# A change to a kernel

A Trainium2 kernel in raw Bass. Each change is traced through the code before it is run; then its result is given, and at the end why.

## The inputs

From the reference program:

~~~python
D_MODEL = 1024
BATCH = 1
SEQ = 512
DEPTH = 1
DEC_BATCH = 8
DEC_SEQ = 1
PAST_LEN = 2048
PAGE_SIZE = 128
HEAD_DIM = 64
N_HEADS = 8
N_KV_HEADS = 2
GROUP = N_HEADS // N_KV_HEADS
ATTN_WIDTH = N_HEADS * HEAD_DIM
KV_WIDTH = N_KV_HEADS * HEAD_DIM
POOL_WIDTH = D_MODEL - ATTN_WIDTH
POOL_WINDOWS = (2, 4, 8, 16)
POOL_GROUP = POOL_WIDTH // len(POOL_WINDOWS)
POOL_BUF = max(POOL_WINDOWS) - 1
IN_WIDTH = ATTN_WIDTH + 2 * KV_WIDTH + POOL_WIDTH
WINDOW = 128
ATTN_BLOCK = 128
N_BUCKETS = 32
MAX_EXACT = 16
REL_MAX_DIST = 128
N_EXPERTS = 32
TOP_K = 4
D_FF = D_MODEL
SWIGLU_LIMIT = 7.0
SWIGLU_ALPHA = 1.702
MOE_BLOCK = 128
EPS = 1e-6
NEG_INF = -1e30
kernel_name = "hybrid_swa_pool_moe_adaln_step"
_drawn_inputs = setup_inputs
def setup_inputs(seed: int = 0) -> dict:
    key = jax.random.key(seed)
    ks = jax.random.split(key, 26)
    def nrm(k, shape, scale):
        return jax.random.normal(k, shape, jnp.float32) * scale
    W_BUF = min(WINDOW, PAST_LEN)
    D = D_MODEL
    return {
        'x_prompt': nrm(ks[0], (BATCH, SEQ, D), 1.0),
        'x_sample': nrm(ks[1], (DEC_BATCH, DEC_SEQ, D), 1.0),
        'cache_k': nrm(ks[2], (DEPTH, DEC_BATCH, W_BUF, N_KV_HEADS, HEAD_DIM), 1.0),
        'cache_v': nrm(ks[3], (DEPTH, DEC_BATCH, W_BUF, N_KV_HEADS, HEAD_DIM), 1.0),
        'state_pool': nrm(ks[4], (DEPTH, DEC_BATCH, POOL_BUF, POOL_WIDTH), 1.0),
        'c_prompt': nrm(ks[5], (BATCH, D), 1.0),
        'c_sample': nrm(ks[6], (DEC_BATCH, D), 1.0),
        'rel_bias': nrm(ks[7], (N_BUCKETS, N_HEADS), 0.5),
        'norm_mix': 1.0 + nrm(ks[8], (DEPTH, D), 0.1),
        'w_ada': nrm(ks[9], (DEPTH, D, 6 * D), D ** -0.5),
        'b_ada': nrm(ks[10], (DEPTH, 6 * D), 0.02),
        'w_in': nrm(ks[11], (DEPTH, D, IN_WIDTH), D ** -0.5),
        'q_norm': 1.0 + nrm(ks[12], (DEPTH, HEAD_DIM), 0.1),
        'k_norm': 1.0 + nrm(ks[13], (DEPTH, HEAD_DIM), 0.1),
        'sinks': nrm(ks[14], (DEPTH, N_HEADS), 1.0),
        'w_pool': nrm(ks[15], (DEPTH, len(POOL_WINDOWS), POOL_GROUP, POOL_GROUP), POOL_GROUP ** -0.5),
        'pool_scale': 0.5 + nrm(ks[16], (DEPTH, POOL_WIDTH), 0.1),
        'w_out': nrm(ks[17], (DEPTH, D, D), D ** -0.5),
        'norm_ffn': 1.0 + nrm(ks[18], (DEPTH, D), 0.1),
        'w_router': nrm(ks[19], (DEPTH, D, N_EXPERTS), D ** -0.5),
        'b_router': nrm(ks[20], (DEPTH, N_EXPERTS), 0.01),
        'w1': nrm(ks[21], (DEPTH, N_EXPERTS, D, 2 * D_FF), D ** -0.5),
        'b1': nrm(ks[22], (DEPTH, N_EXPERTS, 2 * D_FF), 0.01),
        'w2': nrm(ks[23], (DEPTH, N_EXPERTS, D_FF, D), D_FF ** -0.5),
        'b2': nrm(ks[24], (DEPTH, N_EXPERTS, D), 0.01),
    }
def setup_inputs(seed=0):
    import zlib
    import numpy as np
    out = dict(_drawn_inputs(seed))
    spreads = {}
    factors = {'b1': 8.0, 'b2': 8.0}
    for name, (base, spread) in spreads.items():
        noise = np.random.default_rng([zlib.crc32(name.encode()), seed]).standard_normal(out[name].shape)
        drawn = base * np.exp(spread * noise) if base else spread * noise
        out[name] = __import__('jax').numpy.asarray(drawn.astype(out[name].dtype))
    for name, factor in factors.items():
        out[name] = (out[name] * factor).astype(out[name].dtype)
    return out
~~~

## The kernel

This version passes the check below. Parts that the changes do not touch are left out, as marked.

~~~python
from contextlib import ExitStack
import numpy as np
import concourse.bass as bass
from concourse import mybir
from concourse.alu_op_type import AluOpType as ALU
ACT = mybir.ActivationFunctionType
AX_X = mybir.AxisListType.X
F32, F32R, BF16, I32, U32 = (mybir.dt.float32, mybir.dt.float32r, mybir.dt.bfloat16, mybir.dt.int32,
                             mybir.dt.uint32)
P = 128
D = 1024
SEQ, NS = 512, 8
# ... lines 13 to 18 left out
NE, TOPK, DFF = 32, 4, 1024
LIMIT, ALPHA, EPS, NEG = 7.0, 1.702, 1e-6, -1e30
TP = SEQ // P
TT = TP + 1
ROWS = [P] * TP + [NS]
TURN = [0, 1, 2, TP, 3]
KC = D // P
# ... lines 26 to 28 left out
RING = 13
ADA_SLOTS, ADA_MORE = 3, 3
ORDER = "CCBBCBDDADDBBCCDADCBDDADCBCBCBDD"
PINNED = 2
SPLIT = "AB"
CAP = {"A": 256, "B": 128, "C": 64, "D": 32}
ROWS_PER = {"A": 1, "B": 1, "C": 2, "D": 4}
# ... lines 36 to 38 left out
EXTRAS = 24
FAR = 4096
C_KEY, C_RANK, C_NO, C_SLOT = 0, NE, 2 * NE, 3 * NE
N_ROWS = 3 * NE + 256
assert len(ORDER) == NE and ORDER[:PINNED] == "CC"
def counted(per_pass):
    total = [0]
    for p in range(NE):
        total.append(total[-1] + per_pass[p])
    return total
HB = counted([HALVES[c] for c in ORDER])
SB = counted([HALVES[c] if c in SPLIT else 0 for c in ORDER])
BB = counted([2 if c == "A" else 1 for c in ORDER])
# ... lines 52 to 65 left out
for after, unit in zip(FREED, LOADS[RING:]):
    SLOT[unit] = SLOT[after]
ALL_USED = NE * UNITS
SPLIT_UNITS = [unit for unit in pe_order() if ORDER[unit[0]] in SPLIT]
NTH = {unit: n for n, unit in enumerate(SPLIT_UNITS)}
HI = 4
def unit_dmas(p, u):
    return 2 if u < W1_UNITS and ORDER[p] == "A" else 1
def arrivals():
    total, at = [0] * RING, {}
    for unit in LOADS:
        total[SLOT[unit]] += 16 * unit_dmas(*unit)
# ... lines 78 to 83 stand in the diff
    return o["y_prompt"][0, t * P:(t + 1) * P, :] if t < TP else o["y_sample"].rearrange("b t d -> (b t) d")
class Record:
    pass
def build(nc, i, o):
    m = Record()
    m.i, m.o = i, o
    with ExitStack() as ctx:
        def sem(name):
            return ctx.enter_context(nc.semaphore(name))
        m.sem = sem
# ... lines 94 to 97 left out
        def at(name, shape, dt, offset):
            return nc.alloc_sbuf_tensor_at(name, shape, dt, offset=offset)
# ... lines 100 to 138 left out
        def ot(name, shape, dt=F32):
            t = at(name, shape, dt, over[0])
            over[0] += (int(np.prod(shape[1:])) * size[dt] + 31) // 32 * 32
            assert over[0] <= kept_end
            return t
        raw0 = (kept_end + 63) // 64 * 64
        SLOT_B = 2048 * 4
# ... lines 146 to 155 left out
        m.sp = at("sp", [NS * BUF, PW], F32, s3 + 2048)
# ... lines 157 to 167 left out
        m.zero = at("zero", [P, D], F32, H0 + 37120)
# ... lines 169 to 231 left out
        e_at = [raw0 + RING * SLOT_B]
        def et(name, shape, dt=F32):
            t = at(name, shape, dt, e_at[0])
            e_at[0] += (int(np.prod(shape[1:])) * size[dt] + 31) // 32 * 32
            return t
# ... lines 237 to 239 left out
        m.ost = et("ost", [P, D])
        m.bt = et("bt", [16, BIAS_BUFS, 512], F32R)
        e_at[0] = max(e_at[0], H0 + 45696)
        m.sel = et("sel_sb", [16, 5, P], F32R)
        m.sel_row = et("sel_row", [12, 6], F32R)
        m.rows = et("rows_sb", [P, N_ROWS])
        m.offs = et("offs_sb", [P, 3])
        assert e_at[0] <= r0
        x0 = e_at[0]
# ... lines 249 to 253 left out
        hi0, xTl0, aTl0 = raw0 + RING * SLOT_B, x0 + 3 * KC * P * 4, aT0 + 2 * KC * P * 4
# ... lines 255 to 264 left out
        m.slot_raw = ot("slot_raw", [P, 2])
        m.slot_tok = ot("slot_tok", [P, 6, 2], I32)
        m.slot_gate = ot("slot_gate", [P, 6, 2])
# ... lines 268 to 270 left out
        m.part = ot("part", [P, NE])
        m.nov = ot("nov", [P, NE])
        m.ends = ot("ends", [P, NE])
        m.starts = ot("starts", [P, NE])
        m.zero_e = ot("zero_e", [P, NE])
        m.ex = ot("ex", [P, NE])
        m.base = ot("base", [P, EXTRAS])
        m.eid = ot("eid", [P, NE + EXTRAS + 1], I32)
        m.warm = ot("warm", [P, 1])
# ... lines 280 to 289 stand in the diff
        m.yd = dram("yd", [TOK, D], F32)
        m.skew = dram("skew", [NH, P * LINE], F32)
        m.modd = dram("modd", [4, 9, D], F32)
        m.bd = dram("bd", [NE, 12, 512], F32R)
        m.bd_32 = dram("bd_32", [NE, 16, 512], F32R)
        m.raw_in = [sem(f"raw_in{u}") for u in range(RING)]
        m.early_in = sem("early_in")
        m.x1_out, m.x1_last = sem("x1_out"), sem("x1_last")
# ... lines 298 to 301 left out
def head(nc, m):
    i, o, bank, sem = m.i, m.o, m.bank, m.sem
# ... lines 304 to 328 left out
    s.zero_out = signal("zero_out")
# ... lines 330 to 451 left out
    def tok(t):
        return slice(t * P, t * P + ROWS[t])
# ... lines 454 to 473 left out
    with nc.Block() as block:
        @block.sync
        def _(sp):
            sp.dma_start(m.crow[0:NS, :], i["c_sample"]).then_inc(s.c_in, 16)
            sp.dma_start(m.crow[NS:NS + 1, :], i["c_prompt"]).then_inc(s.c_in, 16)
            def load_x(t):
                src = i["x_prompt"][0, tok(t), :] if t < TP else i["x_sample"].rearrange("b t d -> (b t) d")
                sp.dma_start(m.xs[0:ROWS[t], t, :], src).then_inc(x_in[t], 16)
            def load_ada(n):
                c, half = n // 2, n % 2
# ... lines 484 to 489 left out
            def store_mod(k):
                sp.wait_ge(s.mr_ready, 2 * k + 6)
                sp.dma_start(m.modd[k], m.late_rows[:, k * D:(k + 1) * D]).then_inc(s.mod_out, 16)
# ... lines 493 to 520 left out
            def load_bc(k, dst):
                sp.dma_start(dst[:], m.modd[k, NS:NS + 1, :].to_broadcast([P, D])).then_inc(s.bc_in, 16)
# ... lines 523 to 541 left out
            def store_rows(t):
                n = TURN.index(t)
                sp.wait_ge(s.h2_ready, n + 1)
                sp.dma_start(m.h2d[tok(t), :], m.h2[0:ROWS[t], n % 2, :]).then_inc(h2_free[n % 2], 16)
                sp.dma_start(y_rows(o, t), m.xs[0:ROWS[t], t, :]).then_inc(m.x1_out, 16)
# ... lines 547 to 554 left out
            sp.wait_ge(m.x1_out, 3 * 16)
# ... lines 556 to 561 left out
        def _(gp):
# ... lines 563 to 578 left out
            gp.memset(m.zero[:], 0.0).then_inc(s.zeros_ready, 1)
# ... lines 580 to 583 left out
            for t in range(TT):
                gp.memset(m.found[:, :, t, 1], float(P * t - FAR)).then_inc(s.zeros_ready, 1)
# ... lines 586 to 590 left out
            for dst, src in ((m.sinks_bc[:], i["sinks"].to_broadcast([P, NH])),
                             (m.br_bc[:], i["b_router"].to_broadcast([P, NE])),
                             (m.rec[:].rearrange("p g c -> p (g c)"),
                              i["rec"].rearrange("g c -> (g c)").unsqueeze(0).to_broadcast([P, 4 * (BUF + 1)])),
# ... lines 595 to 602 stand in the diff
            gp.wait_ge(s.line_ready, NH)
            gp.dma_start(m.skew.rearrange("h (p n) -> p h n", n=LINE), m.line[:]).then_inc(s.skew_out, 16)
# ... lines 605 to 612 left out
            rows = m.bd.rearrange("e (s l) c -> e s l c", l=2)
            gp.dma_start(rows[:, :, 0, :], m.bb_hi[:].rearrange("e (s c) -> e s c", c=512)).then_inc(s.bb_out, 16)
            gp.dma_start(rows[:, :, 1, :], m.bb_lo[:].rearrange("e (s c) -> e s c", c=512)).then_inc(s.bb_out, 16)
            for l, part in enumerate((m.bb_hi, m.bb_lo)):
                up, down = part[:, 0:2 * D], part[:, 2 * D:3 * D].rearrange("e (q c) -> e q c", c=256)
                of = m.bd_32.rearrange("e (a q l) c -> e a l q c", a=2, l=2)[:, :, l]
                for sec in range(2):
                    cols = slice(256 * sec, 256 * sec + 256)
                    gp.dma_start(of[:, 0, :, cols], up[:, D * sec:D * sec + D].rearrange("e (q c) -> e q c", c=256)
                                 ).then_inc(s.bb_out, 16)
                    gp.dma_start(of[:, 1, :, cols], down).then_inc(s.bb_out, 16)
# ... lines 624 to 639 left out
            for g, w in enumerate(WINDOWS):
# ... lines 641 to 643 left out
                while step < w:
# ... lines 645 to 650 left out
                    gp.tensor_tensor(dst[:, lo_:], src[:, lo_:], src[:, lo_ - step:BUF + SEQ - step],
                                     ALU.add).then_inc(s.pool_step, 1)
# ... lines 653 to 655 left out
                gp.tensor_scalar(src[:, 2 * BUF + 1:], src[:, 2 * BUF + 1:], 1.0 / w, None,
                                 ALU.mult).then_inc(s.pool_step, 1)
                gp.wait_ge(s.pool_step, n + 1)
                gp.tensor_tensor(src[:, BUF:2 * BUF + 1], src[:, BUF:2 * BUF + 1], m.rec[:, g, :],
                                 ALU.mult).then_inc(s.pool_step, 1)
# ... lines 661 to 690 left out
            gp.dma_start(m.rows[:], i["rows"].to_broadcast([P, N_ROWS])).then_inc(s.rows_in, 16)
            gp.dma_start(m.offs[:], i["offs"]).then_inc(s.rows_in, 16)
# ... lines 693 to 695 left out
            for v, dst in ((0, m.gm_s), (2, m.g2_s), (1, m.s2_s)):
                gp.dma_start(dst[:], m.modd[v, 0:NS, :]).then_inc(s.bcs_in, 16)
# ... lines 698 to 703 left out
            for n, t in enumerate(TURN[:3]):
# ... lines 705 to 709 left out
                gate_step(gp.tensor_tensor(ge, ge, m.mask[0:R, t, :], ALU.mult))
                gate_step(gp.tensor_tensor(ge, ge, m.gsum[0:R, t:t + 1].to_broadcast([R, NE]), ALU.mult))
                gate_step(gp.tensor_copy(g1, ge))
                gate_step(gp.tensor_tensor(ge, ge, g1, ALU.subtract))
                gate_step(gp.tensor_copy(g2, ge))
# ... lines 715 to 721 stand in the diff
            for r, name, n in ((0, "norm_mix", 8), (8, "pool_scale", 4)):
                act.dma_start(m.vrow[r:r + n, :], i[name][0].rearrange("(a b) -> a b", b=P)).then_inc(s.vecs_in, 16)
# ... lines 724 to 726 left out
            def norm_x(t):
                R = ROWS[t]
# ... lines 729 to 755 left out
            nc.scalar.copy(m.bb_hi[:], m.bb[:]).then_inc(s.bb_hi_done, 1)
# ... lines 757 to 763 stand in the diff
                act.wait_ge(s.bb_out, BB_ALL)
# ... lines 765 to 851 left out
            def take_h2T(t):
                n = TURN.index(t)
                for half in range(2):
                    act.wait_ge(s.h2_tr, 2 * n + half + 1)
# ... lines 856 to 860 left out
            def store_rows(t):
                n = TURN.index(t)
                act.wait_ge(s.h2_ready, n + 1)
                act.dma_start(m.h2d[tok(t), :], m.h2[0:ROWS[t], n % 2, :]).then_inc(h2_free[n % 2], 16)
                act.dma_start(y_rows(o, t), m.xs[0:ROWS[t], t, :]).then_inc(m.x1_last, 16)
# ... lines 866 to 904 left out
        def _(v):
# ... lines 906 to 958 left out
            for k in range(KC):
                v.tensor_scalar(m.hT[:, k, 0:SEQ], m.hT[:, k, 0:SEQ], m.g1T[:, k, 8:9], m.modT[:, k, 8:9],
                                ALU.mult, ALU.add).then_inc(s.h_ready, 1)
# ... lines 962 to 966 left out
            v.tensor_tensor(m.hT[:, :, SEQ:TOK], m.hT[:, :, SEQ:TOK], m.modT[:, 0:8, 0:NS],
                            ALU.add).then_inc(s.h_ready, 1)
# ... lines 969 to 972 left out
            def take_kT(t):
                v.wait_ge(s.qk_tr, t + 1)
                v.tensor_copy(m.kT[:, :, tok(t)], bank[1][:, 0:2 * P].rearrange("p (k n) -> p k n", k=2)
                              [:, :, 0:ROWS[t]]).then_inc(s.kT_ready, 1)
            for t in range(TT):
# ... lines 978 to 983 left out
                v.tensor_reduce(m.hss[0:R, :], m.sq[0:R, :].rearrange("p (h d) -> p h d", d=HD), AX_X,
                                ALU.add).then_inc(s.hss_ready, 1)
# ... lines 986 to 994 left out
                v.tensor_tensor(keys, zk[0:R, 0:KVW].rearrange("p (g d) -> p g d", d=HD),
                                m.hrs[0:R, NH:].unsqueeze(2).to_broadcast([R, NKV, HD]), ALU.mult).then_inc(s.kn_raw, 1)
# ... lines 997 to 1000 left out
                v.tensor_tensor(keys, keys, m.kn_bc[0:R, :].unsqueeze(1).to_broadcast([R, NKV, HD]),
                                ALU.mult).then_inc(s.kn_raw, 1)
# ... lines 1003 to 1021 left out
            def scores(t):
# ... lines 1023 to 1025 left out
                for j in range(4):
# ... lines 1027 to 1031 left out
                    v.scalar_tensor_tensor(m.Pb[t % 2][:, heads, c0:],
                                           bank[4 + j][:].rearrange("p (a n) -> p a n", a=2)[:, :, c0:],
                                           HD ** -0.5, m.bias[:, heads, c0:], ALU.mult,
                                           ALU.add).then_inc(s.sc_used, 1)
# ... lines 1036 to 1048 left out
            def normed(t):
# ... lines 1050 to 1056 left out
                v.tensor_tensor(m.attn[:].rearrange("p (h d) -> p h d", d=HD),
                                bank[3][:].rearrange("p (h d) -> p h d", d=HD),
                                m.rden[:].unsqueeze(2).to_broadcast([P, NH, HD]), ALU.mult).then_inc(s.attn_ready, 1)
# ... lines 1060 to 1073 left out
            for half in range(2):
                v.wait_ge(s.kc_tr, half + 1)
                v.tensor_copy(m.KcT[:, 4 * half:4 * half + 4, :].rearrange("p k n -> p (k n)"),
                              bank[(6, 1)[half]][:]).then_inc(s.kcT_ready, 1)
            v.wait_ge(s.qT_ready, TT)
            for g in range(NKV):
                for q in range(GROUP):
                    src = 64 * (q % 2)
                    v.tensor_copy(m.qsT[64 * g:64 * g + 64, g, :, q],
                                  m.qT[src:src + 64, 2 * g + q // 2, SEQ:TOK]).then_inc(s.qs_ready, 1)
            v.wait_ge(s.ur_tr, 1)
            v.tensor_copy(m.ulast[:], bank[0][0:BUF, :]).then_inc(s.ur_ready, 1)
            def sample_softmax():
# ... lines 1087 to 1093 left out
                v.tensor_scalar(m.s64[:, 1:2], m.s64[:, 0:1], -1.0, None, ALU.mult).then_inc(s.s_step, 1)
# ... lines 1095 to 1098 left out
                v.tensor_scalar(m.P64[:], m.P64[:], m.s64[:, 4:5], None, ALU.mult).then_inc(s.s_norm, 1)
# ... lines 1100 to 1108 left out
            def route(t):
                R, n = ROWS[t], TURN.index(t)
                v.wait_ge(s.rt_ready, n + 1)
                v.tensor_tensor(m.logits[0:R, t, :], bank[2][0:R, 0:NE], m.br_bc[0:R, :],
                                ALU.add).then_inc(s.logit_ready, 1)
# ... lines 1114 to 1117 left out
                v.tensor_scalar(m.gmax[0:R, t:t + 1], m.v8[0:R, t, 0:1], -1.0, None, ALU.mult).then_inc(s.gate_in, 1)
                step(v.tensor_tensor(m.ohk[0:R, t], m.iota_e[0:R, :].unsqueeze(1).to_broadcast([R, TOPK, NE]),
                                     m.idx[0:R, t, :].unsqueeze(2).to_broadcast([R, TOPK, NE]), ALU.is_equal))
                with nc.allow_low_precision("counts up to 1"):
                    v.tensor_reduce(m.mask[0:R, t, :], m.ohk[0:R, t].rearrange("p k e -> p e k"), AX_X,
                                    ALU.add).then_inc(s.mask_ready, 1)
            def place():
                v.wait_ge(s.pos_ready, 1)
                v.tensor_tensor(m.posm[:].rearrange("p e t -> p t e"),
                                bank[3][:, 0:TT * NE].rearrange("p (t e) -> p t e", e=NE), m.mask[:],
                                ALU.mult).then_inc(s.dest_ready, 1)
# ... lines 1129 to 1132 left out
            def mixed(t):
# ... lines 1134 to 1147 left out
                v.tensor_tensor(m.xs[0:R, t, :], m.xs[0:R, t, :], m.h2[0:R, n % 2, :], ALU.add).then_inc(s.x1_ready, 1)
# ... lines 1149 to 1153 left out
                v.tensor_tensor(m.h2[0:R, n % 2, :], m.h2[0:R, n % 2, :], s2[0:R, :], ALU.add).then_inc(s.h2_ready, 1)
# ... lines 1155 to 1182 left out
        def _(pe):
# ... lines 1184 to 1192 left out
            def ada(n):
                c, half = n // 2, n % 2
# ... lines 1195 to 1203 left out
            def turn_x(t):
                R = ROWS[t]
                pe.wait_ge(s.xn_ready, t + 1)
                for half in range(2):
                    if t:
                        pe.wait_ge((s.xT_act, s.xT_dve)[half], t)
# ... lines 1210 to 1306 left out
            def score(t, banks=range(4)):
# ... lines 1308 to 1310 left out
                for j in banks:
# ... lines 1312 to 1320 left out
                    half = slice(64 * odd, 64 * odd + 64)
# ... lines 1322 to 1509 left out
def experts(nc, m):
    bank, i, o = m.bank, m.i, m.o
    sem = m.sem
    unit_used, gu_free = sem("unit_used"), sem("gu_free")
    gmin_ready, silu_ready, act_ready = sem("gmin_ready"), sem("silu_ready"), sem("act_ready")
# ... lines 1515 to 1521 stand in the diff
    bias_in = [sem(f"b12_in{n}") for n in range(BIAS_BUFS)]
    bias_used, out_ev, scat_done = sem("b12_used"), sem("out_ev"), sem("scat_done")
    xg_init, warmed = sem("xg_init"), sem("warmed")
# ... lines 1525 to 1532 stand in the diff
        return slice(t * P, t * P + ROWS[t])
    def by_64(rows):
        return rows.rearrange("t (a c) -> (t a) c", c=P)
    def blocks(c):
        return 2 if c == "A" else 1
    def extras(eng, body):
        extra = eng.value_load(m.eid[0:1, NE + EXTRAS:NE + EXTRAS + 1], min_val=0, max_val=EXTRAS)
        with eng.Fori(0, EXTRAS // 4) as four:
            with eng.If(four * 4 < extra):
                with eng.Fori(0, 4) as q:
                    with eng.If(four * 4 + q < extra):
                        body(four * 4 + q)
        return extra
# ... lines 1546 to 1554 left out
    def out_banks(c, b):
        if c == "A" and b:
            return bank[2][:], bank[3][:]
        if c in "AB":
            return bank[4][:], bank[5][:]
        return (bank[4][:] if c == "C" else bank[4][:, 0:256],)
    def out_rows(p, b):
        c = ORDER[p]
        if p == NE - 1:
            return m.gu[:, 1, 0:D // ROWS_PER[c]]
# ... lines 1565 to 1570 stand in the diff
            return KC * b + 4 * j, 4
        return (4 * h, 4) if c in "BC" else (0, 2)
    def x_place(c, g):
        return (4 * g, 4) if c in "ABC" else (0, 2)
    with nc.Block() as block:
        @block.sync
        def _(sp):
            m.load_unit(sp, 1, *EARLY[1])
            sp.wait_ge(m.x1_last, 2 * 16)
# ... lines 1580 to 1582 left out
            for n in range(UNITS + 1, len(LOADS)):
# ... lines 1584 to 1588 left out
                if n >= RING:
                    sp.wait_ge(unit_used, USED[FREED[n - RING]])
                m.load_unit(sp, e[p], p, u)
            def load_extra(x):
                ex = sp.value_load(m.eid[0:1, ds(x + NE)], min_val=0, max_val=NE - 1)
                for u in range(UNITS):
# ... lines 1595 to 1627 stand in the diff
                             ).then_inc(bias_in[buf], 16)
            def bias(p):
# ... lines 1630 to 1633 left out
            def copy_columns(e, buf):
                gp.tensor_copy(m.pcol[:, buf, :], m.posm[:, ds(e), :].rearrange("p e t -> p (e t)")).then_inc(pc_ready, 1)
# ... lines 1636 to 1645 left out
            def gather(p):
                if p >= NE:
                    return
                n = ROWS_PER[ORDER[p]]
# ... lines 1650 to 1652 left out
                for b in range(blocks(ORDER[p])):
                    gp.indirect_dma_start(m.xg[p % 2][:, b, 0:D // n], None, h2d_of[n],
# ... lines 1655 to 1669 stand in the diff
            gp.wait_ge(xg_init, 1)
            gather(0)
# ... lines 1672 to 1676 left out
            bias(1)
            gp.wait_ge(eid_ready, 1)
# ... lines 1679 to 1684 stand in the diff
                if p >= 2:
                    scatter(p - 2)
                pick_static(p + 4)
                gather(p + 2)
            def one(x):
                e = gp.value_load(m.eid[0:1, ds(x + NE)], min_val=0, max_val=NE - 1)
                gp.wait_ge(bias_used, x + NE)
                gp.sem_inc(gathers, 1)
# ... lines 1693 to 1698 left out
                gp.sem_inc(gathers, 1)
                gp.indirect_dma_start(m.xg[0][:, 0, :], None, m.h2d,
                                      bass.IndirectOffsetOnAxis(ap=m.slot_tok[:, 0, 0:1], axis=0),
# ... lines 1702 to 1717 stand in the diff
                k, n = x_place(c, g)
                to = (m.xTh if split else m.xT)[buf]
                act.wait_ge(tx_tr, before + g + 1)
                nc.scalar.copy(to[:, k:k + n, :].rearrange("p k n -> p (k n)"), bank[6][:, 0:n * P]).then_inc(x_ev, 1)
            def take_act(c, h, before, split):
                k, n = act_place(c, h)
                to = m.aTh if split else m.aT
                act.wait_ge(ta_tr, before + h + 1)
                nc.scalar.activation(to[:, k:k + n, :].rearrange("p k n -> p (k n)"), bank[7][:, 0:n * P],
                                     ACT.Copy, scale=1.0 / ALPHA).then_inc(a_ev, 1)
            def swish(c, h, before):
                gate = gate_up(c, h)[2]
                act.wait_ge(gmin_ready, before + h + 1)
                nc.scalar.activation(gate, gate, ACT.Silu, scale=ALPHA).then_inc(silu_ready, 1)
            def gated(p):
                if p < 0:
                    return
                c = ORDER[p]
                act.wait_ge(unit_used, USED[p, UNITS - 1])
# ... lines 1737 to 1743 stand in the diff
                        done = nc.scalar.activation(out_rows(p, b)[:, n * w:(n + 1) * w], src, ACT.Copy,
                                                    scale=m.slot_gate[:, p % 6, b:b + 1])
                    done.then_inc(out_ev, 1)
# ... lines 1747 to 1760 left out
            def static_x(p, g):
                if p < NE and g < HALVES[ORDER[p]]:
                    take_x(ORDER[p], g, p % 2, HB[p], ORDER[p] in SPLIT)
            def last_act(p, n):
                if p >= 0:
                    c = ORDER[p]
                    h = (2 if c == "A" else 0) + n
                    if h < HALVES[c]:
                        take_act(c, h, HB[p], c in SPLIT)
# ... lines 1770 to 1775 stand in the diff
                    high_to(USED[p, 0] + 2)
# ... lines 1777 to 1809 left out
            def one(x):
                for g in range(2):
                    take_x("B", g, 0, x * 2 + HB[NE], False)
                for h in range(2):
                    swish("B", h, x * 2 + HB[NE])
                for h in range(2):
# ... lines 1816 to 1821 stand in the diff
                done.then_inc(out_ev, 1)
            act.wait_ge(extra_ready, 1)
            extras(act, one)
        @block.vector
        def _(v):
# ... lines 1827 to 1852 left out
            def indices(p):
# ... lines 1854 to 1856 left out
                n, b = ROWS_PER[c], blocks(c)
# ... lines 1858 to 1863 stand in the diff
                v.tensor_reduce(m.slot_raw[:, 0:b], found[:, :, 0:2], AX_X, ALU.add).then_inc(idx_step, 1)
                if count > 1:
                    v.tensor_reduce(m.slot_gate[:, buf, 0:b], found[:, :, 2:5], AX_X, ALU.add)
# ... lines 1867 to 1872 stand in the diff
                v.tensor_scalar(gate, g, LIMIT, None, ALU.min).then_inc(gmin_ready, 1)
                v.wait_ge(ta_tr, before + first)
                v.tensor_scalar(up, u, LIMIT, -LIMIT, ALU.min, ALU.max).then_inc(gu_free, 1)
            def glu(c, h, before):
                _, _, gate, up = gate_up(c, h)
                v.wait_ge(gu_free, before + h + 1)
                v.wait_ge(silu_ready, before + h + 1)
                v.scalar_tensor_tensor(up, up, 1.0, gate, ALU.add, ALU.mult).then_inc(act_ready, 1)
            def swiglu(p, first, place):
                c = ORDER[p]
                v.wait_ge(unit_used, place)
                if p >= 2 and ORDER[p - 2] == "A" and c in "AB":
                    v.wait_ge(scat_done, 16 * BB[p - 1])
# ... lines 1886 to 1896 left out
            def low_to(place):
                while low_count[0] < len(SPLIT_UNITS) and USED[SPLIT_UNITS[low_count[0]]] <= place:
                    n = low_count[0]
                    slot = SLOT[SPLIT_UNITS[n]]
                    for h in range(2):
                        half = slice(h * D, (h + 1) * D)
# ... lines 1903 to 1906 left out
            def low_x(p, g):
                if p < NE and ORDER[p] in SPLIT and g < HALVES[ORDER[p]]:
# ... lines 1909 to 1913 left out
            def low_act(p, h):
# ... lines 1915 to 1923 stand in the diff
                both = [P, NE, NE]
                step(v.scalar_tensor_tensor(m.key[:], m.cnt[:], float(NE), row(C_KEY, NE), ALU.mult, ALU.add))
                step(v.tensor_tensor(m.cmp[:], m.key[:].unsqueeze(1).to_broadcast(both),
                                     m.key[:].unsqueeze(2).to_broadcast(both), ALU.is_gt))
                step(v.tensor_reduce(m.rank[:], m.cmp[:], AX_X, ALU.add))
                step(v.tensor_tensor(m.cmp[:], m.rank[:].unsqueeze(1).to_broadcast(both),
                                     row(C_RANK, NE).unsqueeze(2).to_broadcast(both), ALU.is_equal))
                step(v.tensor_tensor(m.cmp[:], m.cmp[:], row(C_NO, NE).unsqueeze(1).to_broadcast(both), ALU.mult))
# ... lines 1932 to 1975 left out
            v.tensor_reduce(m.slot_gate[:, 0, 0:1], bank[6][:, 8:11].unsqueeze(1), AX_X, ALU.add).then_inc(gates_ready, 1)
# ... lines 1977 to 1983 left out
            for p in range(NE):
# ... lines 1985 to 1990 stand in the diff
                    low_to(USED[p, 2] + 1)
# ... lines 1992 to 2000 left out
                    low_to(USED[p, 7] + 1)
# ... lines 2002 to 2007 stand in the diff
                low_to(USED[p, 3] + 1)
# ... lines 2009 to 2016 left out
                if p == ORDER.index("A") - 2:
                    extra_passes()
# ... lines 2019 to 2024 stand in the diff
                                       row(C_SLOT, P).unsqueeze(1).to_broadcast([P, TT, P]), ALU.subtract,
# ... lines 2026 to 2031 stand in the diff
                    limit("B", h, x * 2 + HB[NE], 0)
                for h in range(2):
# ... lines 2034 to 2047 stand in the diff
            def mm(out, lhsT, rhs, start=False, stop=False):
                return nc.tensor.matmul(out, lhsT, rhs, start=start, stop=stop, skip_group_check=True)
            def find(c, table, w=5):
                for b in range(blocks(c)):
# ... lines 2052 to 2078 left out
            def turn_act(c, h, before, lows):
                k, n = act_place(c, h)
                up = gate_up(c, h)[3]
                pe.wait_ge(act_ready, before + h + 1)
                pe.wait_ge(a_ev, before + h)
# ... lines 2084 to 2184 left out
            def down(p):
# ... lines 2186 to 2188 left out
                if p:
                    pe.wait_ge(out_ev, BB[p])
# ... lines 2191 to 2217 left out
            for p in range(NE):
# ... lines 2219 to 2222 left out
                if p >= 2 and ORDER[p - 2] == "A" and c in "AB":
                    pe.wait_ge(out_ev, BB[p - 1])
# ... lines 2225 to 2262 left out
            def one(x):
# ... lines 2264 to 2274 left out
                pe.wait_ge(out_ev, x + BB[NE])
# ... lines 2276 to 2296 left out
def constants():
# ... lines 2298 to 2308 left out
    rows = np.zeros((1, N_ROWS), np.float32)
# ... lines 2310 to 2316 left out
    offs = np.zeros((P, 3), np.float32)
# ... lines 2318 to 2322 left out
        for half in range(2):
# ... lines 2324 to 2346 left out
~~~

## The check

Each version is built for the chip and then run in the instruction-level simulator with its race detector on. The run must end, and the outputs must be finite and agree with the reference within bounds. A version can fail by a data race, a semaphore race, a deadlock, NaN or inf, wrong values, a read of memory that it has not written, or a refusal by the build. The simulator fills memory that was never written with NaN and refuses most reads of bytes that still belong to an earlier tile.

## Change 1, to the kernel above

~~~diff
--- before.py
+++ after.py
@@ -78,6 +78,9 @@
         at[unit] = total[SLOT[unit]]
     return at, total
 ARRIVED, SLOT_TOTAL = arrivals()
+assert all(ORDER[p + 1] != "A" and ORDER[p + 2] != "A" for p in range(NE - 2) if ORDER[p] in SPLIT)
+assert ORDER[NE - 1] == ORDER[NE - 2] == "D"
+FAR_ROW = 1 << 18
 def ds(i, n=1):
     return bass.ds(i, n)
 def y_rows(o, t):
@@ -280,10 +283,14 @@
         m.cmp = at("cmp", [P, NE, NE], F32, aT0)
         m.behind = at("behind", [P, EXTRAS, NE], F32, x0 + KC * P * 4)
         m.begun = at("begun", [P, EXTRAS, NE], F32, aT0 + 4096)
-        m.yf = at("yf", [P, TP, D], F32, raw0)
-        m.yfs = at("yfs", [D // NS // 2, P], F32, raw0 + TP * 4096)
-        m.xf = at("xf", [P, TP, D], F32, raw0 + RING * SLOT_B)
-        m.gf = at("gf", [P, D], F32, x0 + 3 * KC * P * 4)
+        m.g_lo = ot("g_lo", [P, 512])
+        m.g_hi = et("g_hi", [P, 512])
+        m.idx_s = et("idx_s", [P, 6, 2], I32)
+        m.beyond = et("beyond", [P, 2])
+        assert e_at[0] <= nc.sbuf_usable_end, e_at[0] - nc.sbuf_usable_end
+        m.ostg = at("ostg", [P, D], F32, aTl0 + KC * P * 4)
+        m.yfs = at("yfs", [D // NS // 2, P], F32, x0 + 5 * KC * P * 4 + 2 * P * 4)
+        m.g_last = at("g_last", [P, D // 4], F32, x0 + 5 * KC * P * 4 + 3 * P * 4)
         m.xfs = at("xfs", [D // NS // 2, P], F32, x0 + 5 * KC * P * 4)
         m.gfs = at("gfs", [D // NS // 2, P], F32, x0 + 5 * KC * P * 4 + P * 4)
         m.h2d = dram("h2d", [TOK, D], F32)
@@ -595,8 +602,7 @@
                              (m.w_pool[:], i["w_pool"][0].rearrange("g k n -> k g n")),
                              (m.sp[:], i["state_pool"][0].rearrange("b t c -> (b t) c"))):
                 gp.dma_start(dst, src).then_inc(s.small_in, 16)
-            for t in range(TT):
-                gp.dma_start(m.yd[tok(t), :], m.zero[0:ROWS[t], :]).then_inc(s.zero_out, 16)
+            gp.dma_start(m.yd[tok(TP), :], m.zero[0:NS, :]).then_inc(s.zero_out, 16)
             gp.dma_start(sk[:, 0:P - 1], ck[:, 1:P]).then_inc(s.new_out, 16)
             gp.dma_start(sv[:, 0:P - 1], cv[:, 1:P]).then_inc(s.new_out, 16)
             gp.dma_start(su[:, 0:BUF - 1], i["state_pool"][0, :, 1:BUF]).then_inc(s.new_out, 16)
@@ -715,7 +721,7 @@
                 gate_step(gp.tensor_tensor(ge, ge, g2, ALU.subtract))
                 gate_step(gp.tensor_copy(g3, ge))
             gp.wait_ge(s.rows_in, 64)
-            gp.wait_ge(s.zero_out, TT * 16)
+            gp.wait_ge(s.zero_out, 16)
             gp.wait_ge(s.bb_out, BB_ALL)
         @block.scalar
         def _(act):
@@ -757,7 +763,7 @@
             def take_qT(t):
                 act.wait_ge(s.qk_tr, t + 1)
                 if not t:
-                    act.wait_ge(s.zero_out, TT * 16)
+                    act.wait_ge(s.zero_out, 16)
                 nc.scalar.copy(m.qT[:, :, tok(t)],
                                bank[0][:].rearrange("p (k n) -> p k n", k=4)[:, :, 0:ROWS[t]]).then_inc(s.qT_ready, 1)
             def take_sample_rows():
@@ -1515,7 +1521,7 @@
     ta_tr, a_ev, tx_tr, x_ev = sem("ta_tr"), sem("a_ev"), sem("tx_tr"), sem("x_ev")
     al_done, xl_done, mid_used, hi_done, lo_done = (sem(n) for n in ("al_done", "xl_done", "mid_used", "hi_done",
                                                                      "lo_done"))
-    idx_step = sem("idx_step")
+    idx_step, far_step, far_ready = sem("idx_step"), sem("far_step"), sem("far_ready")
     xg_in = [sem("xg_in_even"), sem("xg_in_odd")]
     idx_ready, pc_ready = sem("idx_ready"), sem("pc_ready")
     oh_ready, i_done = sem("oh_ready"), sem("i_done")
@@ -1525,8 +1531,12 @@
     eid_ready, extra_ready, rank_step, gates_ready = (sem(n) for n in ("eid_ready", "extra_ready", "rank_step",
                                                                        "gates_ready"))
     summed, gathers, stores = sem("summed"), sem("gathers"), sem("stores")
-    gf_in, f_scaled, f_added, f_ready, f_out = (sem(n) for n in ("gf_in", "f_scaled", "f_added", "f_ready", "f_out"))
-    y_in = [sem(f"y_in{t}") for t in range(TT)]
+    gf_in, f_scaled, f_ready, f_out = (sem(n) for n in ("gf_in", "f_scaled", "f_ready", "f_out"))
+    g_in, y_in = sem("g_in"), sem("y_in")
+    samp_done, wide_scaled, narrow_scaled, last_scaled = (sem(n) for n in ("samp_done", "wide_scaled", "narrow_scaled",
+                                                                         "last_scaled"))
+    y_prompt = o["y_prompt"][0]
+    y_of = {n: y_prompt.rearrange("t (h c) -> (t h) c", h=n) if n > 1 else y_prompt for n in (1, 2, 4)}
     yd_of = {n: m.yd.rearrange("t (h c) -> (t h) c", h=n) if n > 1 else m.yd for n in (1, 2, 4)}
     h2d_of = {n: m.h2d.rearrange("t (h c) -> (t h) c", h=n) if n > 1 else m.h2d for n in (1, 2, 4)}
     def tok(t):
@@ -1565,6 +1575,23 @@
         if b:
             return m.gu[:, 1:3, :].rearrange("p a n -> p (a n)")
         return m.ost[:, 0:D // ROWS_PER[c]]
+    def scaled_rows(p, b):
+        c = ORDER[p]
+        if p == NE - 1:
+            return m.ost[:, 768:D]
+        if c in SPLIT:
+            return out_rows(p, 1) if b else m.ostg[:]
+        return m.ost[:, 512:512 + D // ROWS_PER[c]]
+    def g_columns(c):
+        n = ROWS_PER[c]
+        w = D // max(n, 2)
+        halves = (m.g_lo, m.g_hi)
+        for q in range(max(n, 2)):
+            rows = slice(0, P) if n == 1 else slice(q * P // n, (q + 1) * P // n)
+            cols = slice(q * w, (q + 1) * w) if n == 1 else slice(0, w)
+            yield rows, cols, halves[q * w // 512][rows, q * w % 512:q * w % 512 + w]
+    WIDE = counted([2 * blocks(c) if c in SPLIT else 0 for c in ORDER])
+    NARROW = counted([0 if c in SPLIT or p == NE - 1 else ROWS_PER[c] for p, c in enumerate(ORDER)])
     def act_place(c, h):
         if c == "A":
             j, b = h // 2, h % 2
@@ -1595,33 +1622,24 @@
                     sp.wait_ge(unit_used, x * UNITS + (ALL_USED + u + 1 - UNITS))
                     m.load_unit(sp, ex, 0, u)
             sp.wait_ge(unit_used, USED[SPLIT_UNITS[-1]])
-            sp.dma_start(m.gf[:], m.modd[3, NS:NS + 1, :].to_broadcast([P, D])).then_inc(gf_in, 16)
             sp.dma_start(m.gfs[:], by_64(m.modd[3, 0:NS, :])).then_inc(gf_in, 16)
-            sp.wait_ge(m.x1_out, 3 * 16)
-            sp.wait_ge(m.x1_last, 2 * 16)
-            for t in range(TP):
-                sp.dma_start(m.xf[:, t, :], y_rows(o, t)).then_inc(gf_in, 16)
             sp.dma_start(m.xfs[:], by_64(y_rows(o, TP))).then_inc(gf_in, 16)
+            for q in range(4):
+                sp.dma_start(m.g_last[32 * q:32 * q + 32, :], m.modd[3, NS:NS + 1, 256 * q:256 * q + 256].to_broadcast(
+                    [32, 256])).then_inc(gf_in, 16)
             sp.wait_ge(extra_ready, 1)
             sp.wait_ge(unit_used, ALL_USED)
             extra = extras(sp, load_extra)
             sp.wait_ge(unit_used, extra * UNITS + ALL_USED)
             sp.wait_ge(summed, 1)
-            for t in range(TP):
-                sp.dma_start(m.yf[:, t, :], m.yd[tok(t), :]).then_inc(y_in[t], 16)
-            sp.dma_start(m.yfs[:], by_64(m.yd[tok(TP), :])).then_inc(y_in[TP], 16)
-            for t in range(TP):
-                if t == 1:
-                    sp.wait_ge(f_added, 1)
-                else:
-                    sp.wait_ge(f_ready, max(t, 1))
-                sp.dma_start(y_rows(o, t), m.yf[:, t, :]).then_inc(f_out, 16)
-            sp.wait_ge(f_ready, TP)
+            sp.dma_start(m.yfs[:], by_64(m.yd[tok(TP), :])).then_inc(y_in, 16)
+            sp.wait_ge(f_ready, 1)
             sp.dma_start(by_64(y_rows(o, TP)), m.yfs[:]).then_inc(f_out, 16)
-            sp.wait_ge(f_out, TT * 16)
+            sp.wait_ge(f_out, 16)
         @block.gpsimd
         def _(gp):
             limit = {n: gp.to_reg(TOK * n - 1) for n in (1, 2, 4)}
+            y_limit = {n: gp.to_reg(SEQ * n - 1) for n in (1, 2, 4)}
             def load_bias(e, buf, c):
                 rows, table = (16, m.bd_32) if c == "D" else (12, m.bd)
                 gp.dma_start(m.bt[0:rows, buf, :], table[ds(e), :, :].rearrange("e r c -> (e r) c")
@@ -1655,15 +1673,34 @@
                                           bass.IndirectOffsetOnAxis(ap=m.slot_tok[:, p % 6, b:b + 1], axis=0),
                                           bounds_check=limit[n], oob_is_err=False).then_inc(xg_in[p % 2], 16)
             def scatter(p):
-                n = ROWS_PER[ORDER[p]]
-                for b in range(blocks(ORDER[p])):
+                c = ORDER[p]
+                n = ROWS_PER[c]
+                for b in range(blocks(c)):
                     k = BB[p] + b
                     gp.wait_ge(out_ev, k + 1)
                     if k:
+                        gp.wait_ge(samp_done, 16 * k)
+                    gp.wait_ge(far_ready, p + 1)
+                    gp.indirect_dma_start(yd_of[n],
+                                          bass.IndirectOffsetOnAxis(ap=m.idx_s[:, p % 6, b:b + 1], axis=0),
+                                          out_rows(p, b), None, bounds_check=limit[n], oob_is_err=False,
+                                          compute_op=ALU.add).then_inc(samp_done, 16)
+                    if p == NE - 1:
+                        gp.wait_ge(last_scaled, 1)
+                    elif c not in SPLIT:
+                        gp.wait_ge(narrow_scaled, NARROW[p + 1])
+                    if k:
                         gp.wait_ge(scat_done, 16 * k)
-                    gp.indirect_dma_start(yd_of[n],
+                    if b:
+                        gp.wait_ge(samp_done, 16 * (k + 1))
+                    if c in SPLIT:
+                        for rows, cols, g in g_columns(c):
+                            gp.tensor_tensor(scaled_rows(p, b)[rows, cols], out_rows(p, b)[rows, cols], g,
+                                             ALU.mult).then_inc(wide_scaled, 1)
+                        gp.wait_ge(wide_scaled, WIDE[p] + 2 * b + 2)
+                    gp.indirect_dma_start(y_of[n],
                                           bass.IndirectOffsetOnAxis(ap=m.slot_tok[:, p % 6, b:b + 1], axis=0),
-                                          out_rows(p, b), None, bounds_check=limit[n], oob_is_err=False,
+                                          scaled_rows(p, b), None, bounds_check=y_limit[n], oob_is_err=False,
                                           compute_op=ALU.add).then_inc(scat_done, 16)
             experts_of = [0] * NE
             bias(0)
@@ -1679,6 +1716,9 @@
             for p in range(2, 4):
                 pick_static(p)
             gp.wait_ge(xg_init, 3)
+            gp.wait_ge(g_in, 32)
+            gp.wait_ge(m.x1_out, 3 * 16)
+            gp.wait_ge(m.x1_last, 2 * 16)
             for p in range(NE + 2):
                 if p:
                     bias(p + 1)
@@ -1702,16 +1742,26 @@
                                       bounds_check=limit[1], oob_is_err=False).then_inc(xg_in[0], 16)
                 gp.wait_ge(out_ev, x + (BB[NE] + 1))
                 gp.sem_inc(stores, 1)
-                gp.indirect_dma_start(m.yd, bass.IndirectOffsetOnAxis(ap=m.slot_tok[:, 0, 0:1], axis=0),
+                gp.wait_ge(far_ready, x + (NE + 1))
+                gp.sem_inc(stores, 1)
+                gp.indirect_dma_start(m.yd, bass.IndirectOffsetOnAxis(ap=m.idx_s[:, 0, 0:1], axis=0),
                                       m.ost[:], None, bounds_check=limit[1], oob_is_err=False,
+                                      compute_op=ALU.add).then_inc(samp_done, 16)
+                for rows, cols, g in g_columns("B"):
+                    gp.tensor_tensor(m.ostg[rows, cols], m.ost[rows, cols], g, ALU.mult).then_inc(wide_scaled, 1)
+                gp.wait_ge(wide_scaled, x * 2 + (WIDE[NE] + 2))
+                gp.wait_ge(scat_done, x * 16 + 16 * BB[NE])
+                gp.sem_inc(stores, 1)
+                gp.indirect_dma_start(y_of[1], bass.IndirectOffsetOnAxis(ap=m.slot_tok[:, 0, 0:1], axis=0),
+                                      m.ostg[:], None, bounds_check=y_limit[1], oob_is_err=False,
                                       compute_op=ALU.add).then_inc(scat_done, 16)
                 gp.wait_ge(scat_done, x * 16 + 16 * (BB[NE] + 1))
-            gp.wait_ge(scat_done, 16 * BB[NE])
+                gp.wait_ge(samp_done, x * 16 + 16 * (BB[NE] + 1))
+            gp.wait_ge(samp_done, 16 * BB[NE])
             gp.wait_ge(extra_ready, 1)
-            extras(gp, one)
+            extra = extras(gp, one)
             gp.sem_inc(summed, 1)
-            gp.wait_ge(f_scaled, 2)
-            gp.tensor_tensor(m.yf[:, 1, :], m.yf[:, 1, :], m.xf[:, 1, :], ALU.add).then_inc(f_added, 1)
+            gp.wait_ge(scat_done, extra * 16 + 16 * BB[NE])
         @block.scalar
         def _(act):
             def take_x(c, g, buf, before, split):
@@ -1737,7 +1787,10 @@
                 for b in range(blocks(c)):
                     k = BB[p] + b
                     if k and not b and p < NE - 1:
-                        act.wait_ge(scat_done, 16 * k)
+                        act.wait_ge(samp_done, 16 * k)
+                        if c in SPLIT and ORDER[p - 1] not in SPLIT:
+                            act.wait_ge(scat_done, 16 * k)
+                        act.wait_ge(*((wide_scaled, WIDE[p]) if ORDER[p - 1] in SPLIT else (narrow_scaled, NARROW[p])))
                     outs = out_banks(c, b)
                     for n, src in enumerate(outs):
                         w = src.shape[-1]
@@ -1770,6 +1823,9 @@
             nc.scalar.activation(m.warm[:], m.eps[:], ACT.Silu).then_inc(warmed, 1)
             act.wait_ge(warmed, 1)
             static_x(0, 0)
+            for half, to in enumerate((m.g_lo, m.g_hi)):
+                act.dma_start(to[:], m.modd[3, NS:NS + 1, 512 * half:512 * half + 512].to_broadcast([P, 512])
+                              ).then_inc(g_in, 16)
             for p in range(NE):
                 c = ORDER[p]
                 if c == "A":
@@ -1816,6 +1872,7 @@
                     take_act("B", h, x * 2 + HB[NE], False)
                 act.wait_ge(unit_used, x * UNITS + (ALL_USED + UNITS))
                 act.wait_ge(scat_done, x * 16 + 16 * BB[NE])
+                act.wait_ge(samp_done, x * 16 + 16 * BB[NE])
                 for n, src in enumerate(out_banks("B", 0)):
                     done = nc.scalar.activation(m.ost[:, n * 512:(n + 1) * 512], src, ACT.Copy,
                                                 scale=m.slot_gate[:, 0, 0:1])
@@ -1858,6 +1915,7 @@
                 v.wait_ge(i_done, p + 2 if p else 1)
                 if p >= 6:
                     v.wait_ge(scat_done, 16 * BB[p - 5])
+                    v.wait_ge(samp_done, 16 * BB[p - 5])
                 slots(n, b, p % 6, p + 1)
             def slots(n, b, buf, count):
                 found = bank[6][:, 0:5 * b].rearrange("p (b w) -> p b w", w=5)
@@ -1867,6 +1925,13 @@
                 v.wait_ge(idx_step, count)
                 v.tensor_scalar(m.slot_tok[:, buf, 0:b], m.slot_raw[:, 0:b], float(n),
                                 m.offs[:, n // 2:n // 2 + 1], ALU.mult, ALU.add).then_inc(idx_ready, 1)
+                v.tensor_scalar(m.beyond[:, 0:b], m.slot_raw[:, 0:b], SEQ - 0.5 - FAR, float(FAR_ROW), ALU.is_lt,
+                                ALU.mult).then_inc(far_step, 1)
+                v.wait_ge(far_step, count * 2 - 1)
+                v.tensor_tensor(m.beyond[:, 0:b], m.beyond[:, 0:b], m.slot_raw[:, 0:b], ALU.add).then_inc(far_step, 1)
+                v.wait_ge(far_step, count * 2)
+                v.tensor_scalar(m.idx_s[:, buf, 0:b], m.beyond[:, 0:b], float(n),
+                                m.offs[:, n // 2:n // 2 + 1], ALU.mult, ALU.add).then_inc(far_ready, 1)
             def limit(c, h, before, first):
                 g, u, gate, up = gate_up(c, h)
                 v.wait_ge(act_ready, before + first)
@@ -1915,9 +1980,22 @@
                 if p >= 0 and ORDER[p] in SPLIT and h < HALVES[ORDER[p]]:
                     k, n = act_place(ORDER[p], h)
                     v.wait_ge(a_ev, HB[p] + h + 1)
+                    if ORDER[p] == "A" and h == 1:
+                        before = [q for q in range(p) if ORDER[q] in SPLIT]
+                        if before:
+                            v.wait_ge(scat_done, 16 * BB[before[-1] + 1])
                     v.scalar_tensor_tensor(m.aTl[:, k:k + n, :].rearrange("p k n -> p (k n)"), bank[7][:, 0:n * P],
                                            1.0 / ALPHA, m.aTh[:, k:k + n, :].bitcast(F32).rearrange("p k n -> p (k n)"),
                                            ALU.mult, ALU.subtract).then_inc(al_done, 1)
+            def scale_rows(p):
+                if p >= 0 and ORDER[p] not in SPLIT:
+                    v.wait_ge(out_ev, BB[p + 1])
+                    v.wait_ge(g_in, 32)
+                    if p:
+                        v.wait_ge(scat_done, 16 * BB[p])
+                    for rows, cols, g in g_columns(ORDER[p]):
+                        v.tensor_tensor(scaled_rows(p, 0)[rows, cols], out_rows(p, 0)[rows, cols], g,
+                                        ALU.mult).then_inc(narrow_scaled, 1)
             def last_act(p, n):
                 low_act(p, (2 if ORDER[p] == "A" else 0) + n)
             def ranks():
@@ -1985,6 +2063,7 @@
                 c = ORDER[p]
                 if c == "A":
                     low_to(USED[p, 0] + 2)
+                    scale_rows(p - 2)
                     last_act(p - 1, 0)
                     low_to(USED[p, 1] + 2)
                     last_act(p - 1, 1)
@@ -2002,6 +2081,7 @@
                     swiglu(p, 2, USED[p, 7])
                     continue
                 low_to(USED[p, 1] + 2)
+                scale_rows(p - 2)
                 last_act(p - 1, 0)
                 low_to(USED[p, 2] + 1)
                 indices(p + 2)
@@ -2019,6 +2099,11 @@
             low_to(ALL_USED)
             last_act(NE - 1, 0)
             last_act(NE - 1, 1)
+            v.wait_ge(gf_in, 16 * 6)
+            scale_rows(NE - 2)
+            v.wait_ge(out_ev, BB[NE])
+            v.scalar_tensor_tensor(scaled_rows(NE - 1, 0), out_banks("D", 0)[0], m.slot_gate[:, (NE - 1) % 6, 0:1],
+                                   m.g_last[:], ALU.mult, ALU.mult).then_inc(last_scaled, 1)
             def one(x):
                 v.wait_ge(pc_ready, x * 3 + (2 * NE + 1))
                 v.scalar_tensor_tensor(m.oh[:, :, 0:P], m.pcol[:, 0, :].unsqueeze(2).to_broadcast([P, TT, P]), m.bcol[:, 0:1],
@@ -2026,6 +2111,7 @@
                                        ALU.is_equal).then_inc(oh_ready, 1)
                 v.wait_ge(i_done, x + (NE + 2))
                 v.wait_ge(scat_done, x * 16 + 16 * BB[NE])
+                v.wait_ge(samp_done, x * 16 + 16 * BB[NE])
                 slots(1, 1, 0, x + (NE + 1))
                 v.wait_ge(unit_used, x * UNITS + (ALL_USED + W1_UNITS))
                 for h in range(2):
@@ -2034,14 +2120,10 @@
                     glu("B", h, x * 2 + HB[NE])
             v.wait_ge(extra_ready, 1)
             extras(v, one)
-            v.wait_ge(gf_in, 16 * (2 + TT))
-            for t in range(TT):
-                y, x, g = (m.yf[:, t, :], m.xf[:, t, :], m.gf[:]) if t < TP else (m.yfs[:], m.xfs[:], m.gfs[:])
-                v.wait_ge(y_in[t], 16)
-                v.tensor_tensor(y, y, g, ALU.mult).then_inc(f_scaled, 1)
-                if t != 1:
-                    v.wait_ge(f_scaled, t + 1)
-                    v.tensor_tensor(y, y, x, ALU.add).then_inc(f_ready, 1)
+            v.wait_ge(y_in, 16)
+            v.tensor_tensor(m.yfs[:], m.yfs[:], m.gfs[:], ALU.mult).then_inc(f_scaled, 1)
+            v.wait_ge(f_scaled, 1)
+            v.tensor_tensor(m.yfs[:], m.yfs[:], m.xfs[:], ALU.add).then_inc(f_ready, 1)
         @block.tensor
         def _(pe):
             tr = nc.tensor.transpose
~~~

### Trace

1. The hunks in order:
- Two asserts on `ORDER`, and `FAR_ROW`.
- `yf`, `xf`, `gf` leave. `g_lo`, `g_hi`, `idx_s`, `beyond`, `ostg`, `yfs`, `g_last` come.
- `yd` is zeroed only in its 8 sample rows; both printed `zero_out` waits fall from 80 to 16.
- New semaphores, `y_of`, and the helpers `scaled_rows`, `g_columns`, `WIDE`, `NARROW`.
- The sync tail loads four `g_last` pieces and handles samples only.
- `scatter` becomes a sample scatter to `yd` plus a scaled prompt scatter to `y_prompt`. `one(x)` on Pool, ACT and DVE follows.
- ACT `gated` gets new waits; ACT loads `g_lo`/`g_hi`.
- DVE computes `idx_s`, gets a wait in `low_act`, gets `scale_rows`, and computes the last product.

2. Asserts. SPLIT passes are 2, 3, 5, 8, 11, 12, 16, 19, 22, 25, 27, 29. The A passes are 8, 16, 22; their two predecessors are D D, C D, D D. The order ends "DD". Both asserts hold.

3. Do the indices separate prompt from sample? `found` holds row + 128t - 4096, and an empty slot gives 0. For prompt token 511 raw is -3585, below `SEQ - 0.5 - FAR` = -3584.5, so 262144 is added and the row exceeds `limit`. Sample 512 gives -3584, not below, so it stays. An empty slot also stays and lands near 4096n, out of bounds. At n = 4 the largest value is about 2^20, exact in fp32. Toward `y_of`, sample row 512n exceeds `SEQ * n - 1`. Each row reaches exactly one target, so unzeroed `yd` prompt rows are never accumulated into.

4. `far_step` counts two per call: count 1 waits for 1 and 2, count 32 for 63 and 64, and the first extra (count 33) for 65 and 66. `idx_s[:, p % 6]` is rewritten after `scat_done` and `samp_done` reach 16·BB[p-5], past pass p-6. `beyond` is reused on one DVE queue with a semaphore before each read, and the next call's first write of it follows `v.wait_ge(idx_step, count)`.

5. `g_columns`. C: q = 0, 1, rows 0–63 and 64–127, width 512, from `g_lo` and `g_hi`. D: four 32-row groups, width 256, halves 0, 0, 1, 1 at columns 0, 256, 0, 256. A/B: all rows, two column halves. Inputs and output share a start partition, which satisfies the Trainium skill's VectorE page on two SBUF inputs in one quadrant. GPSIMD only sees SBUF: `ost`, `ostg`, `gu`, `g_lo`, `g_hi`.

6. Who writes `g_lo`/`g_hi`? The two ACT DMAs raise `g_in` to 32. Pool waits 32 before its loop, and `scale_rows` waits 32. `g_last`: sync raises `gf_in` by 2 + 4 DMAs, 96, and DVE waits `16 * 6` first. The prompt base x1 in `y_prompt`: Pool waits `x1_out` 48 and `x1_last` 32 before any scatter.

7. Is `ost` overwritten too early? Narrow p writes `ost[:, 0:512]` or less, after `samp_done` 16·BB[p] and the previous scaling. The previous prompt DMA reads columns from 512, disjoint. A split p fills all 1024 columns; after a narrow pass it also waits `scat_done`. After a split pass (3 after 2), `wide_scaled` WIDE[3] = 2 suffices, because the prompt DMA reads `ostg`. `scale_rows(p)` waits `scat_done` 16·BB[p] before rewriting columns from 512. Each overlap has its wait.

8. Is the in-place scaling of A's second block safe? `out_rows(p, 1)` is `gu[:, 1:3, :]`, still read by the sample DMA. `if b: gp.wait_ge(samp_done, 16 * (k + 1))` precedes the multiplication. The next user of those rows could be B at 11, where `gated(9)` no longer waits for `scat_done`. DVE iteration 11 first calls `scale_rows(9)`, which waits `scat_done` 16·BB[9], covering pass 8. That replaces the removed ordering.

9. `ostg` sits at `aTl0` + 4096, A's block 1 of `aTl`. The first such write is h = 1 (k = 8), which now waits `scat_done` through the last earlier split pass: 5, 12 and 19. A's own scaling waits `out_ev`, and `gated` waits `unit_used` of the last unit, so PE has finished reading. B reaches k = 0..7 only.

10. Can the new waits form a cycle? DVE iteration p runs `scale_rows(p-2)`, needing `out_ev` of p-2 and the prompt scatter of p-3. Pool iteration p-1 runs `scatter(p-3)`, needing `scale_rows(p-3)` from DVE iteration p-1. Together these two steps lead from DVE iteration p back to DVE iteration p-1. `gated(1)` wants NARROW[1] = 2 from DVE iteration 2. In the middle, `indices(18)` at iteration 16 needs scatter 12 from Pool iteration 14. At the end, `gated(30)` wants WIDE[30] from `scatter(29)` in Pool iteration 31, whose predecessor 28 is scaled in DVE iteration 30. `scatter(30)` needs the tail `scale_rows(30)`. The place of `gated` within an ACT iteration is left out; the A branch on ACT opens with `high_to(USED[p, 0] + 2)` as DVE opens with `low_to(USED[p, 0] + 2)`, so no printed line closes a cycle.

11. Last pass: DVE reads `bank[4]` after `out_ev` BB[32], so ACT's read is over. Could an extra pass's PE write bank 4 meanwhile? Its PE work needs `oh_ready` and `act_ready` from later instructions of the same in-order DVE queue. `ost[:, 768:D]` was last used by pass 29; `gated(30)` waited `samp_done` and `wide_scaled`, and DVE follows its `out_ev`.

12. Could increments blur a wait? Every scatter on `samp_done` is issued after 16·k, every one on `scat_done` likewise, so at most one DMA per semaphore is in flight; this honours the Trainium skill's DMA rule on shared semaphores. `one(x)` waits for both at its end, and Pool waits `samp_done` 16·BB[32] before `summed`. Accumulates into one target never overlap.

13. Space: `g_lo` adds 2048 bytes under `kept_end`; `g_hi`, `idx_s`, `beyond` add 2048 + 64 + 32 under a new assert. The lines between `x0` and these calls are left out, so totals and the advance of `e_at` cannot be formed. `yfs` and `g_last` extend the `xfs`/`gfs` strip to 2560 bytes; both load after the last split unit. Nothing printed contradicts the fit.

14. Forecast: every suspicion closed. The riskiest new access is the scaling into `ostg` over `aTl`, closed by the `scat_done` wait in `low_act` and the `unit_used` wait in `gated`. What remains is unseen placement and the order of ACT's iteration. A pass is expected.

Verdict before the run: it passes the check (chance of passing: 76 in 100).

### Result

The version passed the check. It also gave the right result on a Trainium2 chip.

## Why change 1 passed

A near version failed with a data race:

~~~text
RaceCondition: Single-core race (core 0)
WRITE(ost_173) without proper synchronization with prior op READ(ost_173) that updates scat_done to 32, but this WRITE only waited on scat_done >= 16 since its last clear or decrement (1 increments before that are not counted). The prior op is SDMA packets on SWDGE queue 0 (qPoolDynamic) engines 0,1,2,3,4,5,6,7,8,9,10,11,12,13,14,15 (#68 on engine 0).
[cut]
~~~

From that version to this one:

~~~diff
--- before.py
+++ after.py
@@ -1789,4 +1789,6 @@
                     if k and not b and p < NE - 1:
                         act.wait_ge(samp_done, 16 * k)
+                        if c in SPLIT and ORDER[p - 1] not in SPLIT:
+                            act.wait_ge(scat_done, 16 * k)
                         act.wait_ge(*((wide_scaled, WIDE[p]) if ORDER[p - 1] in SPLIT else (narrow_scaled, NARROW[p])))
                     outs = out_banks(c, b)
@@ -1924,5 +1926,5 @@
                 v.tensor_scalar(m.slot_tok[:, buf, 0:b], m.slot_raw[:, 0:b], float(n),
                                 m.offs[:, n // 2:n // 2 + 1], ALU.mult, ALU.add).then_inc(idx_ready, 1)
-                v.tensor_scalar(m.beyond[:, 0:b], m.slot_raw[:, 0:b], SEQ - 0.5, float(FAR_ROW), ALU.is_lt,
+                v.tensor_scalar(m.beyond[:, 0:b], m.slot_raw[:, 0:b], SEQ - 0.5 - FAR, float(FAR_ROW), ALU.is_lt,
                                 ALU.mult).then_inc(far_step, 1)
                 v.wait_ge(far_step, count * 2 - 1)
~~~

The easiest place to break is `m.ost` when a split pass follows a narrow one. A narrow pass leaves scaled rows from column 512 on, and its prompt scatter reads them. A split pass then has ACT fill all 1024 columns. `narrow_scaled` shows only that the scaling finished, not that the DMA has read its result. The line `act.wait_ge(scat_done, 16 * k)`, under `if c in SPLIT and ORDER[p - 1] not in SPLIT:`, closes that gap.

The near version lacks it. Its other differing line, `SEQ - 0.5` without `- FAR`, holds for every slot and would send every sample scatter out of bounds; that is a separate fault of values and orders no access to `ost`. Pass 2 is B after C, so k = 2: ACT waited for `samp_done` 32 and `narrow_scaled` 4. Through `scale_rows(1)`, which waits `scat_done` for 16·BB[1] = 16, that implies only 16. Pass 1's prompt scatter raises `scat_done` to 32. The message prints exactly these two values for `ost`. The writer is likely `gated(2)`, since the message does not name its engine.

The deciding rule comes from the code and the message. The Trainium skill's DMA page agrees that only the full completion count shows a transfer done. The kernel before the change always waited `scat_done` 16·k there, which the change replaced by `samp_done`. The near version on a chip: not run.

The trace in hindsight. Step 7 decided it: it names the split pass that "fills all 1024 columns" and finds that after a narrow pass it "also waits `scat_done`", the line the near version lacked. Its figures recount: WIDE[3] = 2, NARROW[1] = 2, A passes waiting through 5, 12 and 19, a strip of 2560 bytes. Step 13 left the space totals open and step 10 left the place of `gated` open, both on lines left out; the pass settles that the build fits and that this run does not hang. Step 8 also rested on unseen `gate_up` places. The trace did not examine the `x1_out` and `x1_last` waits removed before the `xfs` load.

To carry over. When one scatter is split into two with separate semaphores, recheck every writer that used the old semaphore to know the staging buffer was free: a semaphore for the scaling does not cover the DMA that reads the scaled rows.
